# A change to a kernel

A Trainium2 kernel in raw Bass. Each change is traced through the code before it is run; then its result is given, and at the end why.

## The inputs

From the reference program:

~~~python
D_MODEL = 1024
BATCH = 1
SEQ = 1024
DEPTH = 1
DEC_BATCH = 8
DEC_SEQ = 1
PAST_LEN = 8192
PAGE_SIZE = 128
MLA_HEADS = 8
MLA_NOPE = 64
MLA_ROPE = 32
MLA_VDIM = 64
Q_LORA = 384
KV_LORA = 256
HG_HEADS = 4
HG_DK = 128
HG_DV = 128
HG_CHUNK = 32
MLA_WIDTH = MLA_HEADS * MLA_VDIM
HG_QK = HG_HEADS * HG_DK
HG_WIDTH = HG_HEADS * HG_DV
MIX_WIDTH = MLA_WIDTH + HG_WIDTH
OFF_CKV = Q_LORA
OFF_KR = OFF_CKV + KV_LORA
OFF_HG = OFF_KR + MLA_ROPE
IN_COLS = OFF_HG + 2 * HG_QK + 2 * HG_WIDTH
MEM_TOKENS = 256
MEM_HEADS = 4
MEM_HDIM = 128
D_FF = 2816
CONV_W = 3
Q_BLOCK = 128
ROPE_BASE = 10000.0
EPS = 1e-6
kernel_name = 'hybrid_mla_hgrn2_decode_step'
~~~

The reference program's inputs, by name, type and shape:

~~~text
x_prompt: float32 [1, 1024, 1024]
x_sample: float32 [8, 1, 1024]
mem_prompt: float32 [1, 256, 1024]
cache_ckv: float32 [1, 640, 128, 256]
cache_krope: float32 [1, 640, 128, 32]
page_table: int32 [8, 64]
cache_mem_k: float32 [1, 8, 256, 4, 128]
cache_mem_v: float32 [1, 8, 256, 4, 128]
state_hgrn: float32 [1, 8, 4, 128, 128]
state_conv: float32 [1, 8, 2, 2816]
norm_mix: float32 [1, 1024]
w_in: float32 [1, 1024, 2720]
norm_q: float32 [1, 384]
norm_kv: float32 [1, 256]
w_uq: float32 [1, 384, 8, 96]
w_uk: float32 [1, 256, 8, 64]
w_uv: float32 [1, 256, 8, 64]
hg_lb_raw: float32 [2, 512]
norm_hg: float32 [1, 128]
w_out: float32 [1, 1024, 1024]
norm_memx: float32 [1, 1024]
norm_mem: float32 [1, 1024]
w_mq: float32 [1, 1024, 4, 128]
w_mk: float32 [1, 1024, 4, 128]
w_mv: float32 [1, 1024, 4, 128]
w_mo: float32 [1, 4, 128, 1024]
norm_ffn: float32 [1, 1024]
w_up: float32 [1, 1024, 5632]
conv_w: float32 [1, 3, 2816]
conv_b: float32 [1, 2816]
w_down: float32 [1, 2816, 1024]
norm_final: float32 [1024]
~~~

## The kernel

This version passes the check below. Parts that the changes do not touch are left out, as marked.

~~~python
from contextlib import ExitStack
import numpy as np
import concourse.bass as bass
from concourse import mybir
ALU = mybir.AluOpType
ACT = mybir.ActivationFunctionType
AX = mybir.AxisListType.X
F32 = mybir.dt.float32
F32R = mybir.dt.float32r
I32 = mybir.dt.int32
U32 = mybir.dt.uint32
P = 128
# ... lines 13 to 16 left out
NS = 8
# ... lines 18 to 21 left out
NPG = 64
H = 8
NOPE, ROPE, VD = 64, 32, 64
QK = NOPE + ROPE
QL, KVL = 384, 256
KQ, KV = QL // P, KVL // P
# ... lines 28 to 46 left out
GP = 16
NG = NPG // GP
GT = NS * NG
# ... lines 50 to 52 left out
def build_program(nc, i, o):
    ctx = ExitStack()
    with ctx:
# ... lines 56 to 71 left out
        ident = keep("ident", [P, P])
        causal = keep("causal", [P, P])
        hmask = keep("hmask", [P, P], U32)
        ones = keep("ones", [P, P])
        sel = keep("sel", [P, 8])
# ... lines 77 to 84 left out
        small = keep("small", [P, 128])
        idx = keep("idx", [P, GT], I32)
# ... lines 87 to 102 left out
        PS = ctx.enter_context(nc.psum_tensor("PS", [P, 8, 512], F32))
# ... lines 104 to 113 left out
        (cqr, ckvT, trig, cqh, cql) = place(
            B0 + HG * TT * 4, B1, ("cqr", [P, KQ, TT], F32), ("ckvT", [P, KV, TT], F32), ("trig", [P, TT], F32),
# ... lines 116 to 118 left out
        ckh, ckl0 = place(R1, Q0, ("ckh", [P, KV, TT], F32R), ("ckl0", [P, TT], F32R))
        Pr = place(R1, Q0, *[(f"Pr{n}", [P, T], F32) for n in range(2)])
        PT0, = place(R1 + KV * TT * 4, Q0, ("PT0", [P, NT, P], F32))
        MO, V, PT1 = place(Q0, B1, ("MO", [P, 4, TT], F32), ("V", [P, NT, 512], F32), ("PT1", [P, NT, P], F32))
        V1 = Q0 + 4 * TT * 4
        kro, ckvos = place(V1 + 16384, B1, ("kro", [P, NT + 1, ROPE], F32), ("ckvos", [NS, KVL], F32))
        ckvo, = place(S0, S0 + 2 * 4128, ("ckvo", [P, NT, KVL], F32))
        PTr = [PT0, PT1]
        qT, kT = place(A0, A1, ("qT", [P, H, TT], F32), ("kT", [P, H, TT], F32))
        cos4, sin4, ropeA = (at(n, [P, TT], F32, A0 + (H + 4 + k) * TT * 4) for k, n in enumerate(("cos4", "sin4", "ropeA")))
        ckl1 = at("ckl1", [P, TT], F32R, A0 + (2 * H - 1) * TT * 4)
        ropeB, ckl = RB1, [ckl0, ckl1]
        wuv = at("wuv", [P, KV, 512], F32, S0 + 3 * 4128)
# ... lines 132 to 138 stand in the diff
        KPT = at("KPT", [P, KSLOTS, 1024], F32, W0)
        KRT = at("KRT", [P, 2, 512], F32, W0 + KSLOTS * 4096)
        wukT = at("wukT", [P, H, KVL], F32, R1)
# ... lines 142 to 154 stand in the diff
        qm, MKT, MV = place(A0, A1, ("qm", [P, MH, TT], F32), ("MKT", [P, MH, MT], F32), ("MV", [P, 2, ME], F32))
        M0 = A0 + MH * TT * 4 + 8192
        mraw0, mraw1, memT, mh, ml, mvT = place(M0, A1, ("mraw0", [P, D], F32), ("mraw1", [P, D], F32), ("memT", [P, KD, MT], F32),
                                                ("mh", [P, KD, MT], F32R), ("ml", [P, KD, MT], F32R), ("mvT", [P, MH, MT], F32))
        mraw = [mraw0, mraw1]
# ... lines 160 to 174 left out
        def sem(name):
            return ctx.enter_context(nc.semaphore(name))
        psum_full = {"d": sem("dense_full"), "r": sem("rec_full")}
        freed = {n: sem(f"freed_{n}") for n in ("v", "s", "rv", "rs")}
        ident_in, consts_in = sem("ident_in"), sem("consts_in")
        x_in = [sem(f"x_in{n}") for n in range(4)]
        w_in_sem = [sem(f"w_in{n}") for n in range(2)]
        w_hi_done, w_split = sem("w_hi_done"), sem("w_split")
        hi_done, lo_done, sq_done, ss_done = sem("hi_done"), sem("lo_done"), sem("sq_done"), sem("ss_done")
        rstd_new, rstd_raw = sem("rstd_new"), sem("rstd_raw")
        vstep, sstep, pstep = sem("vstep"), sem("sstep"), sem("pstep")
        pg_new = sem("pg_new")
        sb_in, sb_out, hst_out = sem("sb_in"), sem("sb_out"), sem("hst_out")
        lb_diff, lb_exp = sem("lb_diff"), sem("lb_exp")
        f_raw, g_raw = sem("f_raw"), sem("g_raw")
        f_exp, f_den, f_rec, f_sig, f_new, f_log = [sem(n) for n in ("f_exp", "f_den", "f_rec", "f_sig", "f_new", "f_log")]
        b_new, b_exp, b_nexp, chain_new = [sem(n) for n in ("b_new", "b_exp", "b_nexp", "chain_new")]
        gate_new, g_exp, g_den, g_rec, qk_new = [sem(n) for n in ("gate_new", "g_exp", "g_den", "g_rec", "qk_new")]
        o_sq, o_ms, o_rstd = sem("o_sq"), sem("o_ms"), sem("o_rstd")
        os_ms, os_rstd, os_new = sem("os_ms"), sem("os_rstd"), sem("os_new")
        ones_set = sem("ones_set")
        wuk_in, qs_new, qz_new = sem("wuk_in"), sem("qs_new"), sem("qz_new")
# ... lines 197 to 203 stand in the diff
        sk_in, sv_in = [sem(f"sk_in{n}") for n in range(2)], sem("sv_in")
        qs_set, prod_done, s_max, s_exp, s_new2 = sem("qs_set"), sem("prod_done"), sem("s_max"), sem("s_exp"), sem("s_new2")
        ab_new, conv_new, conv_exp, act_new, act_hi, act_lo = [sem(n) for n in ("ab_new", "conv_new", "conv_exp", "act_new", "act_hi", "act_lo")]
        tail_out = sem("tail_out")
        y_out = [sem(f"y_out{n}") for n in range(4)]
        cs_out = sem("cs_out")
        trig_in, wuv_in, ckv_out, kr_out = sem("trig_in"), sem("wuv_in"), sem("ckv_out"), sem("kr_out")
        kv_sq, kv_sum, kv_new, kv_hi, kv_lo, krT_new = [sem(n) for n in ("kv_sq", "kv_sum", "kv_new", "kv_hi", "kv_lo", "krT_new")]
        trig4_in, cq_new, q_new, krk_new = sem("trig4_in"), sem("cq_new"), sem("q_new"), sem("krk_new")
        p_max, p_new = sem("p_max"), sem("p_new")
        uses, nth, last_of = {}, {"d": 0, "r": 0, "v": 0, "s": 0, "rv": 0, "rs": 0}, {}
        def use(key, banks, by):
            before = [last_of[b] for b in banks if b in last_of]
            stream = "r" if by[0] == "r" else "d"
            nth[stream] += 1
            nth[by] += 1
            uses[key] = (nth[stream], banks, by, nth[by], before, stream)
            for b in banks:
                last_of[b] = (by, nth[by])
# ... lines 223 to 231 left out
        def full(eng, key):
            eng.wait_ge(psum_full[uses[key][5]], uses[key][0])
        def emptied(eng, key):
            eng.wait_ge(freed[uses[key][2]], uses[key][3])
        def bank(key, n=0):
            return PS[:, uses[key][1][n], :]
        def chunks(key, lo=0, hi=P, n=CH):
            b = uses[key][1]
            return PS[lo:hi, b[0]:b[0] + NCH, 0:n]
# ... lines 241 to 256 left out
        for c in range(KV):
            job(("ckv", c), KD, [(0, cols(w_in, OFF_CKV + c * P, OFF_CKV + (c + 1) * P))])
        job("kr", KD, [(0, cols(w_in, OFF_KR - NOPE, OFF_KR + ROPE)), (96, cols(w_in, OFF_KR + 16, OFF_KR + 32)),
# ... lines 260 to 345 left out
        for p2 in range(2, H // 2):
# ... lines 347 to 349 left out
        for p2 in range(H // 2):
# ... lines 351 to 356 left out
        units = [(q, h) for q in range(NT) for h in range(H)]
# ... lines 358 to 363 left out
                use(("pt", u, half), [4 + half], "sv"[half])
            if n + 2 < len(units):
                plan_s(units[n + 2])
            if u[1] % 2:
                use(("po", u[0], u[1] // 2), [6 + u[1] // 2 % 2], "s")
# ... lines 369 to 374 stand in the diff
        plan_parts(0)
        use(("ps", 0), [4], "s")
        for g in range(GT):
# ... lines 378 to 391 stand in the diff
            if h in (1, 2):
                for half in range(2):
                    use(("mx", h - 1, half), [6 + half], "sv"[half])
            use_dense(("mq", h))
            if h == 0:
# ... lines 397 to 441 left out
        def load_weight(sp, j):
            if j >= 2:
                sp.wait_ge(w_split, j - 1)
            if j in (job_no[("out", 0)], job_no[("out", 1)]):
                full(sp, ("pp", GT - 1, 1))
# ... lines 447 to 462 left out
        def _(sp):
            sp.dma_start(ident[:, :], i["ident"]).then_inc(ident_in, 16)
# ... lines 465 to 478 left out
            sp.dma_start(OTMP[0:GT, 0, 0:GP].bitcast(I32), i["page_table"].rearrange("b (g j) -> (b g) j", j=GP)).then_inc(consts_in, 16)
# ... lines 480 to 483 left out
            for j in range(2, len(jobs)):
# ... lines 485 to 494 left out
                if j == job_no[("uk", H // 2 - 1)]:
                    sp.wait_ge(rstd_new, 3)
                    sp.dma_start(wuk[:, :, :], cols(w_uk, 0, H * NOPE)).then_inc(wuk_in, 16)
# ... lines 498 to 513 left out
                if j == job_no[("us", 1)]:
                    sp.wait_ge(rstd_new, 3)
                    sp.dma_start(wuv[:, :, :], cols(w_uv, 0, H * VD)).then_inc(wuv_in, 16)
# ... lines 517 to 522 left out
            for n in range(4):
                sp.wait_ge(y_out[n], 16 * len(range(n, NT + 1, 4)))
            for sm, n in ((sb_out, HG), (hst_out, HG), (ckv_out, 2), (kr_out, 2), (mk_out, 1), (mv_out, 1), (tail_out, 2), (cs_out, 1)):
                sp.wait_ge(sm, 16 * n)
        def sequence_values(eng, step, b):
            eng.wait_ge(seq_wd, b + 1)
# ... lines 529 to 535 stand in the diff
            def step(ins):
                steps[0] += 1
                ins.then_inc(pstep, 1)
                gp.wait_ge(pstep, steps[0])
            def split_weight(j):
                k = jobs[j][1]
# ... lines 542 to 550 left out
            def load_pages(g):
                if g == 0:
                    emptied(gp, "idx")
                full(gp, ("go", g - 4) if g >= 4 else ("po", NT - 1, H // 2 - 1))
# ... lines 555 to 558 left out
            gp.memset(ones[:, :], 1.0).then_inc(ones_set, 1)
            gp.memset(eps[:, :], EPS).then_inc(ones_set, 1)
            for j in range(len(jobs)):
                if j == job_no[("out", 0)]:
                    for g in range(GT):
                        load_pages(g)
                        if g >= NG and g % NG == NG - 1:
                            sequence_values(gp, step, g // NG - 1)
                split_weight(j)
        @block.tensor
        def _(pe):
            def begin(key):
                for by, n in uses[key][4]:
                    pe.wait_ge(freed[by], n)
            def end(ins, stream="d"):
                ins.then_inc(psum_full[stream], 1)
            def dense(name, hi, lo, ready, n=CH, m=P, order=None, tile=lambda t: t, then=lambda t: None):
                j, k = job_no[name], jobs[job_no[name]][1]
                begin(name)
                pe.wait_ge(w_split, j + 1)
                wh, wl = wtile(whi, j), wtile(wlo, j)
                for t in order or range(k):
                    ready(t)
                    first, last = (order or range(k))[0], (order or range(k))[-1]
                    for c in range(len(uses[name][1])):
# ... lines 584 to 588 left out
                    if t == last:
                        end(ins)
# ... lines 591 to 605 left out
            def turn(key, tiles):
                begin(key)
                at_ = 0
                for tile in tiles:
                    w = tile.shape[0]
                    ins = pe.transpose(bank(key)[0:tile.shape[1], at_:at_ + w], tile, ident[0:w, 0:w])
                    at_ += w
                end(ins, uses[key][5])
# ... lines 614 to 651 left out
            def hg_out(h, half):
# ... lines 653 to 656 left out
                for n in range(4):
                    c0 = n * P
                    pe.matmul(bank(key)[:, c0:c0 + P], AT[:, half, n, :], vtok[:, 4 * half + n, :], start=True, stop=False,
                              skip_group_check=True)
# ... lines 661 to 740 left out
            for n in range(NT):
# ... lines 742 to 748 left out
                elif n == 4:
                    begin("kro")
                    for m in range(NT):
                        ins = pe.transpose(bank("kro")[:, m * ROPE:m * ROPE + ROPE], trig[96:P, m * P:m * P + P], ident[96:P, 96:P])
                    end(ins)
                elif n == 5:
                    turn("ckvs", [ckvT[:, c, T:TT] for c in range(KV)])
                elif n == 6:
                    begin("krs")
                    end(pe.transpose(bank("krs")[0:NS, 0:ROPE], trig[96:P, T:TT], ident[96:P, 96:P]))
            def attention_scores(u):
                q, h = u
                key = ("S", u)
                begin(key)
# ... lines 763 to 767 left out
                end(ins)
            def turn_probabilities(n, u):
# ... lines 770 to 772 left out
                for half in range(halves):
                    turn(("pt", u, half), [Pr[n % 2][:, m * P:m * P + P] for m in range(4 * half, min(q + 1, 4 * half + 4))])
            def attention_values(n, u):
                q, h = u
                key = ("po", q, h // 2)
                begin(key)
                for m in range(q + 1):
                    for hh in range(2):
# ... lines 781 to 785 left out
                        ins = pe.matmul(PS[r:r + 64, uses[key][1][0], 0:P], V[:, m, c:c + VD], PTr[hh][:, m, :],
                                        start=(m == 0), stop=(m == q), skip_group_check=True)
                end(ins)
            emptied(pe, ("uk", H // 2 - 1))
# ... lines 790 to 800 left out
            for n in range(4):
                turn(("wk", n), [wuk[:, c, (2 * n + hh) * NOPE:(2 * n + hh + 1) * NOPE] for hh in range(2) for c in range(KV)])
            begin("qlat")
            for n in range(4):
                emptied(pe, ("wk", n))
            for c in range(KV):
                for h in range(H):
# ... lines 808 to 813 stand in the diff
                pe.wait_ge(kr_turned, g + 1)
                for r in range(4):
                    q4 = slice(32 * r, 32 * r + 32)
                    pe.matmul(PS[0:H, r, :], qr[q4, b, :], kr[q4, :], start=True, stop=False, skip_group_check=True,
                              tile_position=(32 * r, 0))
                for n in range(4):
                    pe.wait_ge(kp_turned, 4 * g + n + 1)
                    kp = KPT[:, (4 * g + n) % KSLOTS, :]
                    for l in range(2):
                        s = 2 * n + l + 1
                        j = 32 * (s % 4)
                        for r in range(4):
                            q4 = slice(32 * r, 32 * r + 32)
                            ins = pe.matmul(PS[j:j + H, r, :], qlatR[q4, 2 * n + l, b, :], kp[q4, l * 512:l * 512 + 512],
                                            start=(s < 4), stop=(s > 4), skip_group_check=True, tile_position=(32 * r, j))
                            if n == 3 and l == 1 and r % 2:
                                end(ins)
# ... lines 831 to 834 left out
            def sum_scores(g):
                key = ("ps", g)
                begin(key)
                for r in range(4):
                    emptied(pe, ("pp", g, r // 2))
                    for j in range(4):
                        ins = pe.matmul(PS[32 * j:32 * j + 32, uses[key][1][0], r * P:r * P + P], sel32[:, :],
                                        pieces[:, r, j * P:j * P + P], start=(r == 0), stop=(r == 3), skip_group_check=True)
                end(ins)
            def turn_weights(g):
                emptied(pe, ("ps", g))
                turn(("gpt", g), [Ps[g % 2][:, n * P:n * P + P] for n in range(4)])
            def group_values(g):
                key = ("go", g)
                begin(key)
# ... lines 850 to 855 stand in the diff
                end(ins)
            pe.wait_ge(part_zero, 1)
            part_scores(0)
            sum_scores(0)
            for g in range(GT):
                if g + 1 < GT:
# ... lines 862 to 890 stand in the diff
                for c in range(KV):
                    ins = pe.matmul(bank("oT")[:, p2 * 16:p2 * 16 + 16], wuv[:, c, p2 * P:p2 * P + P], lat[:, c, :, 2 * p2:2 * p2 + 2],
                                    start=(c == 0), stop=(c == KV - 1))
            end(ins)
            order = [4, 5, 6, 7, 0, 1, 2, 3]
            for c in range(KD):
                dense(("out", c), CHi, CLo, lambda t: pe.wait_ge(cat_lo, order.index(t) + 1), order=order)
            def memory_turns(h, t):
                if (h, t) == (1, 0):
                    sample_sums("memx")
                elif (h, t) in ((1, 1), (2, 0)):
                    pe.wait_ge(mem_in, 32)
                    for half in range(2):
                        turn(("mx", h - 1, half), [mraw[h - 1][:, (4 * half + k) * P:(4 * half + k + 1) * P] for k in range(4)])
# ... lines 905 to 910 left out
            begin("stat_mem")
            end(pe.matmul(bank("stat_mem")[:, 0:MT], ones[:, :], SS[:, 0:MT], start=True, stop=True))
# ... lines 913 to 915 left out
            for m in range(2):
                emptied(pe, ("mk", MH - 1))
                turn(("mko", m), [MKT[:, h, m * P:m * P + P] for h in range(MH)])
            for m in range(2):
                emptied(pe, ("mv", MH - 1))
                turn(("mvt", m), [mvT[:, h, m * P:m * P + P] for h in range(MH)])
            begin("qs")
            for h in range(MH):
                ins = pe.transpose(bank("qs")[0:NS, h * P:h * P + P], qm[:, h, T:TT], ident[:, :])
            end(ins)
            def memory_scores(n):
                q, hp = munits[n]
                key = ("ms", n)
                begin(key)
# ... lines 930 to 932 left out
                end(ins)
            memory_scores(0)
            memory_scores(1)
            for n, (q, hp) in enumerate(munits):
                pe.wait_ge(m_new, n + 1)
                turn(("mpt", n), [Pm[n % 2][:, hh, m * P:m * P + P] for hh in range(2) for m in range(2)])
# ... lines 939 to 941 left out
                begin(key)
# ... lines 943 to 1010 left out
        def _(act):
            steps = [0]
            def step(ins):
                steps[0] += 1
                ins.then_inc(sstep, 1)
                act.wait_ge(sstep, steps[0])
            def rstd_rows(key, out, width):
# ... lines 1018 to 1025 left out
                act.activation(out, out, ACT.Exp, scale=-0.5).then_inc(freed["s"], 1)
            def rstd_columns(stage, out, width, between=lambda: None):
# ... lines 1028 to 1030 left out
                act.activation(SS[:, 0:T], PS[:, b:b + 2, :].rearrange("p b n -> p (b n)"), ACT.Identity, bias=eps[:, 0:1], scale=1.0 / width).then_inc(freed["s"], 1)
# ... lines 1032 to 1034 left out
                act.activation(SS[:, T:TT], bank(key)[:, 0:NS], ACT.Identity, bias=eps[:, 0:1], scale=1.0 / width).then_inc(freed["s"], 1)
                emptied(act, key)
                step(act.activation(out, SS[:, :], ACT.Ln))
                act.activation(out, out, ACT.Exp, scale=-0.5).then_inc(rstd_raw, 1)
            def rstd(out, src, width, done):
                step(act.activation(out, src, ACT.Ln, bias=eps[0:out.shape[0], 0:1], scale=1.0 / width))
                act.activation(out, out, ACT.Exp, scale=-0.5).then_inc(done, 1)
# ... lines 1042 to 1052 left out
            for n in range(NT + 1):
                if n == 4:
                    act.wait_ge(lb_diff, 1)
                    act.activation(lbt[:, 4:12], lbt[:, 4:12], ACT.Exp).then_inc(lb_exp, 1)
# ... lines 1057 to 1059 left out
                act.activation(XT[:, 0:4, n * P:n * P + w], bank(key)[:, 0:4 * w].rearrange("p (k t) -> p k t", k=4),
                               ACT.Copy).then_inc(freed["s"], 1)
# ... lines 1062 to 1065 left out
            def turned_out(h, name, half, dst):
                key = (name, h, half)
                full(act, key)
                act.activation(dst[:, 4 * half:4 * half + 4, :].rearrange("p n v -> p (n v)"), bank(key), ACT.Copy).then_inc(freed["rs"], 1)
            def update_out(h, half, c):
# ... lines 1071 to 1074 left out
                act.activation(U[:, c, :, :].rearrange("p n v -> p (n v)"), bank(key), ACT.Copy).then_inc(freed["rs"], 1)
# ... lines 1076 to 1088 left out
            def reciprocal_seed(out, den, ready, done, n):
                act.wait_ge(ready, n)
                step(act.activation(out, den, ACT.Ln))
                act.activation(out, out, ACT.Exp, scale=-1.0).then_inc(done, 1)
            for h in range(HG + 1):
# ... lines 1094 to 1098 left out
                if here:
                    act.wait_ge(f_raw, h + 1)
                    act.activation(t0[:, :], t0[:, :], ACT.Exp, scale=-1.0).then_inc(f_exp, 1)
# ... lines 1102 to 1114 left out
                if here:
# ... lines 1116 to 1118 left out
                    act.activation(v0[:, :], HGO[:, h, :], ACT.Exp, scale=-1.0).then_inc(g_exp, 1)
                if h:
                    update_out(r, 1, 2), update_out(r, 1, 3)
                if here:
                    act.wait_ge(b_new, h + 1)
                    act.activation(t2[:, 0:T], t0[:, 0:T], ACT.Exp).then_inc(b_exp, 1)
                    act.activation(t0[:, 0:T], t0[:, 0:T], ACT.Exp, scale=-1.0).then_inc(b_nexp, 1)
# ... lines 1126 to 1150 left out
            def nope_out(p2):
# ... lines 1152 to 1154 left out
                act.activation(by3(qT[0:NOPE, 2 * p2 + 1, :]), chunks(key, 64, P), ACT.Copy, scale=SCALE).then_inc(freed["s"], 1)
# ... lines 1156 to 1159 left out
            def keys_out(p2):
# ... lines 1161 to 1163 left out
                act.activation(by3(kT[0:NOPE, 2 * p2 + 1, :]), chunks(key, 64, P), ACT.Copy).then_inc(freed["s"], 1)
# ... lines 1165 to 1176 left out
            rope_keys(range(4, H)).then_inc(krk_new, 1)
            full(act, "kro")
            act.activation(kro[:, 0:NT, :].rearrange("p n r -> p (n r)"), bank("kro")[:, 0:NT * ROPE], ACT.Copy).then_inc(freed["s"], 1)
            full(act, "krs")
            act.activation(kro[0:NS, NT, :], bank("krs")[0:NS, 0:ROPE], ACT.Copy).then_inc(freed["s"], 1)
# ... lines 1182 to 1187 left out
            def exp_scores(n, u):
# ... lines 1189 to 1193 left out
                b0 = uses[("S", u)][1][0]
                act.activation(Pr[n % 2][:, 0:w], PS[:, b0:b0 + 2, :].rearrange("p b k -> p (b k)")[:, 0:w], ACT.Exp,
                               bias=small[:, 96 + n % 4:97 + n % 4], accum_out=small[:, 100 + n % 4:101 + n % 4]).then_inc(freed["s"], 1)
# ... lines 1197 to 1199 left out
            for n, u in enumerate(units):
# ... lines 1201 to 1208 left out
                act.activation(PTr[n % 2][:, 0:m, :].rearrange("p m q -> p (m q)"), bank(("pt", u, 0))[:, 0:m * P], ACT.Copy).then_inc(freed["s"], 1)
                if n + 2 < len(units):
                    exp_scores(n + 2, units[n + 2])
                if h % 2:
                    key = ("po", q, h // 2)
                    full(act, key)
                    act.activation(MO[:, h // 2, q * P:q * P + P], bank(key)[:, 0:P], ACT.Copy).then_inc(freed["s"], 1)
            def copy_out(key, out, src):
                full(act, key)
                act.activation(out, src, ACT.Copy).then_inc(freed["s"], 1)
            for n in (0, 2):
                copy_out(("wk", n), wukT[0:NOPE, 2 * n:2 * n + 2, :].rearrange("p h l -> p (h l)"), bank(("wk", n))[0:NOPE, :])
            def parts_out(g):
                for half in range(2):
                    copy_out(("pp", g, half), pieces[:, 2 * half:2 * half + 2, :], PS[:, 2 * half:2 * half + 2, :])
            def group_exp(g):
# ... lines 1225 to 1227 left out
                act.activation(Ps[g % 2][:, :].rearrange("p (t r c) -> p r t c", t=4, r=4),
                               bank(("ps", g)).rearrange("p (r t c) -> p r t c", t=4, r=4), ACT.Exp, bias=nmax[:, g:g + 1], accum_out=lsum[:, g:g + 1])\
                   .then_inc(freed["s"], 1)
            def sequence_weights(b):
                act.wait_ge(seq_w, b + 1)
                act.wait_ge(seq_l, b)
                if b:
                    act.wait_ge(seq_o, b)
                act.activation(wgt, nmax[:, NG * b:NG * b + NG], ACT.Exp, bias=nmS[:, b:b + 1], scale=-1.0).then_inc(seq_wd, 1)
            parts_out(0)
            group_exp(0)
            for g in range(GT):
                full(act, ("gpt", g))
                if g >= 2:
                    full(act, ("go", g - 2))
# ... lines 1243 to 1248 stand in the diff
                if g + 1 < GT:
# ... lines 1250 to 1259 stand in the diff
                if t == 0:
                    emptied(act, "oT")
                src = MO[:, t, :] if t < 4 else HGO[:, t - 4, :]
                act.activation(CHi[:, t, :], src, ACT.Copy).then_inc(cat_hi, 1)
            split_and_square("memx", 8, XT, BH, lambda k: emptied(act, ("out", k)), KD)
# ... lines 1265 to 1279 left out
            def memory_exp(n):
# ... lines 1281 to 1283 left out
                for hh in range(2):
                    c = 2 * (n % 4) + hh
                    ins = act.activation(Pm[n % 2][:, hh, :], bank(("ms", n))[:, hh * MT:hh * MT + MT], ACT.Exp,
                                         bias=small[:, c:c + 1], accum_out=small[:, 8 + c:9 + c])
                ins.then_inc(freed["s"], 1)
# ... lines 1289 to 1300 left out
            act.activation(scr[0:32, :], bank("sct")[0:32, 0:MT], ACT.Exp, bias=small[0:32, 40:41],
                           accum_out=small[0:32, 41:42]).then_inc(freed["s"], 1)
# ... lines 1303 to 1308 left out
            for f in range(NF):
                act.wait_ge(conv_new, f + 1)
                act.activation(cu[:, :], cu[:, :], ACT.Exp, scale=-1.0).then_inc(conv_exp, 1)
# ... lines 1312 to 1325 left out
            act.activation(small[0:NS, NT:NT + 1], small[0:NS, NT:NT + 1], ACT.Exp, scale=-0.5).then_inc(freed["s"], 1)
            emptied(act, "rtok")
            act.wait_ge(tail_out, 32)
            for n in range(NT + 1):
# ... lines 1330 to 1334 left out
                act.activation(yst[n % 4][0:w, 0:512], bank(key)[0:w, :], ACT.Copy, scale=small[0:w, n:n + 1]).then_inc(freed["s"], 1)
        @block.vector
        def _(ve):
            steps = [0]
            def step(ins):
                steps[0] += 1
                ins.then_inc(vstep, 1)
                ve.wait_ge(vstep, steps[0])
            def bc(ap, axis, n):
                shape = list(ap.shape)
                return ap.unsqueeze(axis).broadcast_to(shape[:axis] + [n] + shape[axis:])
            taken = {"v": 0, "rv": 0}
            def take(ins, by="v"):
                taken[by] += 1
                ins.then_inc(freed[by], 1)
            def take_now(ins, by="v"):
                take(ins, by)
                ve.wait_ge(freed[by], taken[by])
# ... lines 1353 to 1360 left out
            ve.tensor_copy(SB[0:GT, 0, :].rearrange("g (a b) -> g a b", b=8), bc(OTMP[0:GT, 0, 0:GP].bitcast(I32), 2, 8)).then_inc(pg_new, 1)
# ... lines 1362 to 1379 left out
            def split_and_sum(gain, src, hi, lo, n, before=lambda k: None):
                w = src.shape[2]
                for k in range(n):
# ... lines 1383 to 1389 left out
                    if k:
# ... lines 1391 to 1393 left out
                        ve.tensor_tensor(SS[:, 0:w], SS[:, 0:w], SQ[:, 0:w], ALU.add).then_inc(ss_done, 1)
# ... lines 1395 to 1400 left out
            def refine(key, r, w=TT):
# ... lines 1402 to 1409 left out
                ve.scalar_tensor_tensor(out=r, in0=var, scalar=1.5, in1=r, op0=ALU.add, op1=ALU.mult).then_inc(rstd_new, 1)
# ... lines 1411 to 1416 left out
            def hg_denominator(h, t, ready, done):
                ve.wait_ge(ready, h + 1)
                ve.tensor_scalar(t[:, :], t[:, :], EMAX, 1.0, ALU.min, ALU.add).then_inc(done, 1)
# ... lines 1420 to 1441 left out
            def hg_keys(h):
# ... lines 1443 to 1448 left out
                ve.tensor_tensor(t2[:, 0:T].rearrange("p (c t) -> p c t", t=CK), t1[:, 0:T].rearrange("p (c t) -> p c t", t=CK),
                                 bc(dec[:, :], 2, CK), ALU.mult).then_inc(qk_new, 1)
# ... lines 1451 to 1474 left out
            def hg_mean_square(h, half):
                ve.wait_ge(o_sq, 2 * h + half + 1)
                ve.tensor_reduce(smp[:, 16:20], AT[:, half, :, :], AX, ALU.add).then_inc(o_ms, 1)
# ... lines 1478 to 1500 left out
            def hg_sample_out(h):
# ... lines 1502 to 1508 left out
                ve.tensor_reduce(OTMP[0:NS, 2, 0:1], OTMP[0:NS, 1, :], AX, ALU.add).then_inc(os_ms, 1)
# ... lines 1510 to 1571 left out
            for k in range(1, KQ):
# ... lines 1573 to 1576 left out
                ve.tensor_tensor(SS[:, :], SS[:, :], SQ[:, :], ALU.add).then_inc(ss_done, 1)
# ... lines 1578 to 1588 left out
            ve.tensor_tensor(SS[:, :], SS[:, :], SQ[:, :], ALU.add).then_inc(kv_sum, 1)
# ... lines 1590 to 1615 left out
            emptied(ve, ("un", H // 2 - 1))
            ve.tensor_copy(small[:, 0:16].rearrange("p (c b) -> p c b", c=KV), ckvT[:, :, T:TT])
            ve.tensor_copy(small[96:P, 16:24], trig[96:P, T:TT])
            step(ve.tensor_copy(small[0:QK, 24:88].rearrange("p (h b) -> p h b", h=H), qT[0:QK, :, T:TT]))
            for n in range(NT):
                full(ve, ("v", n))
                take(ve.tensor_copy(V[:, n, :], bank(("v", n))))
                if n < 4:
                    key = ("ckvo", 2 * n)
                    full(ve, key)
                    take(ve.tensor_copy(ckvo[:, 2 * n:2 * n + 2, :].rearrange("p n l -> p (n l)"), bank(key)))
                elif n == 5:
                    full(ve, "ckvs")
                    take(ve.tensor_copy(ckvos[:, :], bank("ckvs")[0:NS, 0:KVL]))
            def softmax_max(n, u):
# ... lines 1631 to 1634 left out
                b0 = uses[key][1][0]
                diagonal = PS[:, b0 + q // 4, (q % 4) * P:(q % 4 + 1) * P]
                step(ve.tensor_tensor(diagonal, diagonal, causal[:, :], ALU.add))
                ve.tensor_reduce(small[:, 96 + n % 4:97 + n % 4], PS[:, b0:b0 + 2, :].rearrange("p b k -> p (b k)")[:, 0:w], AX, ALU.max,
                                 negate=True).then_inc(p_max, 1)
            def softmax_scale(n, u):
                w = (u[0] + 1) * P
                emptied(ve, ("S", u))
                step(ve.reciprocal(small[:, 104 + n % 4:105 + n % 4], small[:, 100 + n % 4:101 + n % 4]))
                ve.tensor_scalar(Pr[n % 2][:, 0:w], Pr[n % 2][:, 0:w], small[:, 104 + n % 4:105 + n % 4], None, ALU.mult).then_inc(p_new, 1)
# ... lines 1645 to 1647 left out
            for n, u in enumerate(units):
                q, h = u
                if q >= 4:
# ... lines 1651 to 1654 left out
                    take(ve.tensor_copy(PTr[n % 2][:, 4:q + 1, :].rearrange("p m q -> p (m q)"), bank(key)[:, 0:(q - 3) * P]))
# ... lines 1656 to 1659 left out
            full(ve, ("po", NT - 1, H // 2 - 1))
            ve.tensor_reduce(sel32[:, :], ident[:, :].rearrange("p (j h) -> p h j", j=4), AX, ALU.add)
            for r in range(4):
                ve.tensor_copy(qr[32 * r:32 * r + 32, :, :], small[64:96, 24:88].rearrange("p (h b) -> p b h", h=H))
            ve.tensor_copy(krs0, small[96:P, 16:24]).then_inc(qz_new, 1)
            for n in (1, 3):
                full(ve, ("wk", n))
                take(ve.tensor_copy(wukT[0:NOPE, 2 * n:2 * n + 2, :].rearrange("p h l -> p (h l)"), bank(("wk", n))[0:NOPE, :]))
            full(ve, "qlat")
            for a in range(4):
                for r in range(4):
# ... lines 1671 to 1676 stand in the diff
                ve.wait_ge(page_in[g % 4], 32 * (g // 4 + 1))
                if g >= 2:
                    full(ve, ("pp", g - 2, 1))
                ve.transpose(KRT[:, g % 2, :], rk[g % 4][:, :, :].rearrange("p t r -> p (t r)")).then_inc(kr_turned, 1)
            def turn_key_pair(g, n):
# ... lines 1682 to 1689 left out
            def group_max(g):
                full(ve, ("ps", g))
                ve.tensor_reduce(nmax[:, g:g + 1], bank(("ps", g)), AX, ALU.max, negate=True).then_inc(g_max, 1)
                if g % NG == NG - 1:
                    b = g // NG
                    ve.wait_ge(g_max, g + 1)
                    ve.tensor_reduce(nmS[:, b:b + 1], nmax[:, NG * b:NG * b + NG], AX, ALU.min).then_inc(seq_w, 1)
# ... lines 1697 to 1703 stand in the diff
            for g in range(GT):
                if g + 1 < GT:
                    turn_rope_keys(g + 1)
                    for n in range(3):
                        turn_key_pair(g + 1, n)
                if g and g % NG == 0:
                    sequence_total(g // NG - 1)
# ... lines 1711 to 1747 stand in the diff
            take(ve.tensor_copy(MO[64:P, :, T:TT], oT[64:P, 1, :, :]))
            for n in range(KD):
                t = (n + 4) % KD
                src = MO[:, t, :] if t < 4 else HGO[:, t - 4, :]
                ve.wait_ge(cat_hi, n + 1)
                ve.tensor_tensor(CLo[:, t, :], src, CHi[:, t, :], ALU.subtract).then_inc(cat_lo, 1)
            def residual(name):
                def add(k):
                    key = (*name, k)
                    full(ve, key)
                    take_now(ve.tensor_tensor(by3(XT[:, k, :]), chunks(key), by3(XT[:, k, :]), ALU.add))
                return add
            split_and_sum(8, XT, BH, BL, KD, residual(("out",)))
            refine("stat_memx", RB1)
            def queries_out(h):
                key = ("mq", h)
                full(ve, key)
                take(ve.scalar_tensor_tensor(out=by3(qm[:, h, :]), in0=chunks(key), scalar=MSCALE, in1=by3(RB1[:, :]), op0=ALU.mult, op1=ALU.mult))
            queries_out(0)
            for m in range(2):
# ... lines 1768 to 1771 left out
                take(ve.tensor_copy(memT[:, 4:8, m * P:m * P + P], bank(key).rearrange("p (k t) -> p k t", k=4)))
# ... lines 1773 to 1776 left out
            for name, dst in (("mk", MKT), ("mv", mvT)):
                for h in range(MH):
                    key = (name, h)
                    full(ve, key)
                    take(ve.tensor_tensor(dst[:, h, :], bank(key)[:, 0:MT], RB2[:, 0:MT], ALU.mult))
            full(ve, "qs")
            take_now(ve.tensor_copy(QS[0:NS, :], bank("qs")[0:NS, :]))
            ve.tensor_copy(OH[0:NS, :, :], bc(ident[0:NS, 0:NS], 2, P)).then_inc(qs_set, 1)
            def memory_max(n):
                full(ve, ("ms", n))
                c = 2 * (n % 4)
                ve.tensor_reduce(small[:, c:c + 2], bank(("ms", n)).rearrange("p (h m) -> p h m", h=2), AX, ALU.max, negate=True).then_inc(m_max, 1)
            memory_max(0)
            memory_max(1)
            def memory_scale(n):
                c = 2 * (n % 4)
                emptied(ve, ("ms", n))
                step(ve.reciprocal(small[:, 16 + c:18 + c], small[:, 8 + c:10 + c]))
                ve.tensor_tensor(Pm[n % 2][:, :, :], Pm[n % 2][:, :, :], bc(small[:, 16 + c:18 + c], 2, MT), ALU.mult).then_inc(m_new, 1)
            memory_scale(0)
            for n, (q, hp) in enumerate(munits):
# ... lines 1798 to 1804 left out
                if n % 2 == 0:
# ... lines 1806 to 1809 left out
                    ve.tensor_reduce(sc[:, :, MH * b:MH * b + MH], prod[:, :, :].rearrange("p t (h e) -> p t h e", h=MH), AX, ALU.add).then_inc(prod_done, 1)
                    ve.wait_ge(prod_done, b + 1)
            full(ve, "sct")
            ve.tensor_reduce(small[0:32, 40:41], bank("sct")[0:32, 0:MT], AX, ALU.max, negate=True).then_inc(s_max, 1)
            emptied(ve, "sct")
            step(ve.reciprocal(small[0:32, 42:43], small[0:32, 41:42]))
            ve.tensor_scalar(scr[0:32, :], scr[0:32, :], small[0:32, 42:43], None, ALU.mult).then_inc(s_new2, 1)
# ... lines 1817 to 1896 left out
    ins, outs = {}, {}
    for name, a in arrays.items():
        ins[name] = nc.dram_tensor(f"in_{name}_dram", a.shape, mybir.dt.from_np(a.dtype), kind="ExternalInput").ap()
# ... lines 1900 to 1904 left out
~~~

## The check

Each version is built for the chip and then run in the instruction-level simulator with its race detector on. The run must end, and the outputs must be finite and agree with the reference within bounds. A version can fail by a data race, a semaphore race, a deadlock, NaN or inf, wrong values, a read of memory that it has not written, or a refusal by the build. The simulator fills memory that was never written with NaN and refuses most reads of bytes that still belong to an earlier tile.

## Change 1, to the kernel above

~~~diff
--- before.py
+++ after.py
@@ -132,7 +132,7 @@
         wuk = at("wuk", [P, KV, 512], F32, S0 + 2 * 4128)
         rc0, rk0, rc1, rk1, rc2, rk2, Oacc, qlat, qr, sel32 = place(
             A0, A1, *[x for n in range(3) for x in ((f"rc{n}", [P, GP, KVL], F32), (f"rk{n}", [P, GP, ROPE], F32))],
-            ("Oacc", [P, NS, KVL], F32), ("qlat", [P, KV, NS, H], F32), ("qr", [P, NS, H], F32), ("sel32", [P, 32], F32))
+            ("Oacc", [P, NS, KVL + 4], F32), ("qlat", [P, KV, NS, H], F32), ("qr", [P, NS, H], F32), ("sel32", [P, 32], F32))
         pieces, qlatR, rk3 = place(R1, Q0, ("pieces", [P, 4, 512], F32), ("qlatR", [P, 2 * KV * 2, NS, H], F32), ("rk3", [P, GP, ROPE], F32))
         rc3, Og = place(V1, B1, ("rc3", [P, GP, KVL], F32), ("Og", [P, NG, KVL], F32))
         rc, rk = [rc0, rc1, rc2, rc3], [rk0, rk1, rk2, rk3]
@@ -142,13 +142,16 @@
         Ps = place(S0, S0 + 4128, *[(f"Ps{n}", [P, 512], F32) for n in range(2)])
         PTs = place(S0 + 2 * 4128, S0 + 3 * 4128, *[(f"PTs{n}", [P, 4, P], F32) for n in range(2)])
         dsm = at("dsm", [P, TT], F32, S0 + 4128)
-        nmax, lsum, nmS, Lseq, wgt, fac = (dsm[:, a:b] for a, b in ((0, 32), (32, 64), (64, 72), (72, 80), (80, 84), (88, 96)))
+        nmax, lsum, nmS, wgt, fac = (dsm[:, a:b] for a, b in ((0, 32), (32, 64), (64, 72), (80, 84), (88, 96)))
         lprod = dsm[:, 96:100]
-        nMx, snew, wnew, expd = dsm[0:NS, 104:136], dsm[0:NS, 136:144], dsm[0:NS, 168:176], dsm[0:NS, 200:328]
+        nMx, snew, wnew, expd = dsm[0:NS, 104:136], dsm[0:NS, 136:144], dsm[0:NS, 168:200], dsm[0:NS, 200:328]
         sprod = dsm[0:NS, 328:392].rearrange("p (b h) -> p b h", b=NS)
-        LS, WD = dsm[:, 584:648], dsm[0:NS, 648:712]
+        ckvN = dsm[0:NS, 392:392 + KVL + 1]
         lat = dsm[:, 712:840].rearrange("p (c b h) -> p c b h", c=KV, b=NS)
-        ltmp = dsm[:, 840:968].rearrange("p (c b h) -> p c b h", c=KV, b=NS)
+        linv = dsm[:, 1008:1010]
+        selF, selW = Ps[0][:, 0:256].rearrange("p (b h) -> p b h", b=NS), Ps[0][:, 256:384].rearrange("p (g h) -> p g h", g=NG)
+        WD = Ps[1][0:NS, 0:256].rearrange("p (b h) -> p b h", b=NS)
+        latN = PTs[0][:, :, :].rearrange("p n k -> p (n k)").rearrange("p (k l) -> p k l", k=2)
         krs0 = dsm[0:ROPE, 968:976]
         CHi, CLo = place(A0, A1, ("CHi", [P, KD, TT], F32R), ("CLo", [P, KD, TT], F32R))
         BH, BL = place(B0, B1, ("BH", [P, KD, TT], F32R), ("BL", [P, KD, TT], F32R))
@@ -197,7 +200,7 @@
         page_in = [sem(f"page_in{n}") for n in range(4)]
         part_zero, kr_turned, kp_turned, kp_used = [sem(n) for n in ("part_zero", "kr_turned", "kp_turned", "kp_used")]
         g_max, seq_w, seq_wd, seq_l, seq_o = sem("g_max"), sem("seq_w"), sem("seq_wd"), sem("seq_l"), sem("seq_o")
-        c_new, c_exp, c_diff, c_fac, ls_new, lat_new = [sem(n) for n in ("c_new", "c_exp", "c_diff", "c_fac", "ls_new", "lat_new")]
+        c_new, c_exp, c_diff, c_fac, sel_new, lat_one, lat_new = [sem(n) for n in ("c_new", "c_exp", "c_diff", "c_fac", "sel_new", "lat_one", "lat_new")]
         cat_hi, cat_lo = sem("cat_hi"), sem("cat_lo")
         mem_in, mk_out, mv_out = sem("mem_in"), sem("mk_out"), sem("mv_out")
         m_max, m_new, om_hi = sem("m_max"), sem("m_new"), sem("om_hi")
@@ -369,6 +372,8 @@
         for n in range(4):
             use(("wk", n), [n], "sv"[n % 2])
         use("qlat", [4], "v")
+        use("snew", [6], "v")
+        use("ckvn", [7], "v")
         def plan_parts(g):
             use(("pp", g, 0), [0, 1], "s")
             use(("pp", g, 1), [2, 3], "s")
@@ -378,14 +383,15 @@
             use(("gpt", g), [7], "s")
             if g + 1 < GT:
                 plan_parts(g + 1)
+            else:
+                use("m1", [0], "v")
+                use("m2", [1], "v")
             use(("go", g), [6], "s")
             if g + 1 < GT:
                 use(("ps", g + 1), [4 + (g + 1) % 2], "s")
-        use("m1", [0], "v")
-        use("snew", [1], "v")
-        use("m2", [2], "v")
-        use("fin", [3], "v")
-        use("oT", [4], "v")
+        use("fin", [2, 3], "v")
+        use("lt", [4], "v")
+        use("oT", [5], "v")
         for c in range(KD):
             use_dense(("out", c))
         for h in range(MH):
@@ -529,7 +535,7 @@
             emptied(eng, ("go", NG * b + NG - 1))
             step(eng.tensor_tensor(Og[:, :, :], Og[:, :, :], wgt.unsqueeze(2).broadcast_to([P, NG, KVL]), ALU.mult))
             step(eng.tensor_tensor(Og[:, 0:2, :], Og[:, 0:2, :], Og[:, 2:4, :], ALU.add))
-            eng.tensor_tensor(Oacc[:, b, :], Og[:, 0, :], Og[:, 1, :], ALU.add).then_inc(seq_o, 1)
+            eng.tensor_tensor(Oacc[:, b, 0:KVL], Og[:, 0, :], Og[:, 1, :], ALU.add).then_inc(seq_o, 1)
         @block.gpsimd
         def _(gp):
             steps = [0]
@@ -808,6 +814,13 @@
                     ins = pe.matmul(bank("qlat")[:, c * 64 + h * NS:c * 64 + h * NS + NS], wukT[0:NOPE, h, c * P:c * P + P],
                                     small[0:NOPE, 24 + h * NS:24 + h * NS + NS], start=True, stop=True)
             end(ins)
+            begin("snew")
+            emptied(pe, "qlat")
+            for c in range(KV):
+                pe.matmul(bank("snew")[0:NS, 0:64], small[:, 8 * c:8 * c + 8], qlat[:, c, :, :].rearrange("p b h -> p (b h)"),
+                          start=(c == 0), stop=False, skip_group_check=True)
+            end(pe.matmul(bank("snew")[0:NS, 0:64], krs0, qr[0:ROPE, :, :], start=False, stop=True, skip_group_check=True))
+            turn("ckvn", [small[:, 8 * c:8 * c + 8] for c in range(KV)])
             def part_scores(g):
                 begin(("pp", g, 0)), begin(("pp", g, 1))
                 b, kr = g // NG, KRT[:, g % 2, :]
@@ -850,6 +863,9 @@
                 emptied(pe, ("gpt", g))
                 k = uses[key][1][0]
                 for n in range(4):
+                    if (g, n) == (GT - 1, 2):
+                        pe.wait_ge(c_diff, 1)
+                        turn("m2", [expd])
                     for j in range(4):
                         ins = pe.matmul(PS[32 * j:32 * j + 32, k, 0:KVL], PTs[g % 2][:, n, 32 * j:32 * j + 32], rc[g % 4][:, 4 * j + n, :],
                                         start=(n == 0), stop=(n == 3), skip_group_check=True)
@@ -862,29 +878,25 @@
                     part_scores(g + 1)
                 else:
                     turn_weights(g)
+                    pe.wait_ge(seq_w, NS)
+                    turn("m1", [nmS])
                 group_values(g)
                 if g + 1 < GT:
                     sum_scores(g + 1)
-            pe.wait_ge(seq_o, NS)
-            turn("m1", [nmS])
-            begin("snew")
-            for c in range(KV):
-                pe.matmul(bank("snew")[0:NS, 0:64], small[:, 8 * c:8 * c + 8], qlat[:, c, :, :].rearrange("p b h -> p (b h)"),
-                          start=(c == 0), stop=False, skip_group_check=True)
-            end(pe.matmul(bank("snew")[0:NS, 0:64], krs0, qr[0:ROPE, :, :], start=False, stop=True, skip_group_check=True))
-            pe.wait_ge(c_diff, 1)
-            turn("m2", [expd])
-            pe.wait_ge(ls_new, 1)
+            pe.wait_ge(sel_new, 1)
+            pe.wait_ge(seq_o, NS - 1)
             begin("fin")
-            fin = bank("fin")
-            pe.matmul(fin[:, 0:64], ones[:, :], LS, start=True, stop=False, skip_group_check=True)
-            pe.matmul(fin[:, 0:64], ones[0:NS, :], WD, start=False, stop=True, skip_group_check=True)
-            pe.matmul(fin[:, 64:128], ones[0:NS, :], WD, start=True, stop=True, skip_group_check=True)
-            for c in range(KV):
-                for b in range(NS):
-                    ins = pe.matmul(fin[:, P + c * 64 + b * H:P + c * 64 + b * H + H], Oacc[:, b, c * P:c * P + P], sel[:, :],
-                                    start=True, stop=True, skip_group_check=True)
+            for b in range(NS):
+                r, k = 32 * (b % 4), uses["fin"][1][b // 4]
+                pe.matmul(PS[r:r + 32, k, 0:KVL + 1], selF[:, b, :], Oacc[:, b, 0:KVL + 1], start=True, stop=False, skip_group_check=True)
+                if b == NS - 1:
+                    emptied(pe, ("go", GT - 1))
+                    for g in range(NG):
+                        pe.matmul(PS[r:r + 32, k, 0:KVL], selW[:, g, :], Og[:, g, :], start=False, stop=False, skip_group_check=True)
+                ins = pe.matmul(PS[r:r + 32, k, 0:KVL + 1], WD[:, b, :], ckvN, start=False, stop=True, skip_group_check=True)
             end(ins)
+            pe.wait_ge(lat_one, 1)
+            turn("lt", [latN[:, k, c * P:c * P + P] for k in range(2) for c in range(KV)])
             pe.wait_ge(lat_new, 1)
             begin("oT")
             for p2 in range(H // 2):
@@ -1243,6 +1255,11 @@
                 copy_out(("gpt", g), PTs[g % 2][:, :, :].rearrange("p n k -> p (n k)"), bank(("gpt", g)))
                 if g + 1 < GT:
                     parts_out(g + 1)
+                else:
+                    act.wait_ge(c_new, 1)
+                    act.activation(wnew[:, 0:H], wnew[:, 0:H], ACT.Exp).then_inc(c_exp, 1)
+                    act.wait_ge(c_diff, 2)
+                    act.activation(fac, fac, ACT.Exp).then_inc(c_fac, 1)
                 if g % NG == 0 and g:
                     act.wait_ge(seq_o, g // NG)
                 copy_out(("go", g), Og[:, g % NG, :], bank(("go", g))[:, 0:KVL])
@@ -1250,10 +1267,6 @@
                     group_exp(g + 1)
                     if g % NG == NG - 2:
                         sequence_weights(g // NG)
-            act.wait_ge(c_new, 1)
-            act.activation(wnew, wnew, ACT.Exp).then_inc(c_exp, 1)
-            act.wait_ge(c_diff, 2)
-            act.activation(fac, fac, ACT.Exp).then_inc(c_fac, 1)
             full(act, "oT")
             for n in range(KD):
                 t = (n + 4) % KD
@@ -1671,6 +1684,14 @@
                     ve.tensor_copy(qlatR[32 * r:32 * r + 32, a::4, :, :],
                                    bank("qlat")[32 * a:32 * a + 32, 0:P].rearrange("p (c h b) -> p c b h", c=KV, h=H))
             take_now(ve.tensor_copy(qlat[:, :, :, :], bank("qlat")[:, 0:P].rearrange("p (c h b) -> p c b h", c=KV, h=H)))
+            full(ve, "snew")
+            take_now(ve.tensor_tensor(sprod, bank("snew")[0:NS, 0:64].rearrange("p (b h) -> p b h", b=NS), bc(ident[0:NS, 0:NS], 2, H), ALU.mult))
+            step(ve.tensor_reduce(snew, sprod.rearrange("p b h -> p h b"), AX, ALU.add))
+            full(ve, "ckvn")
+            take(ve.tensor_copy(ckvN[:, 0:KVL], bank("ckvn")[0:NS, 0:KVL]))
+            ve.memset(ckvN[:, KVL:KVL + 1], 1.0)
+            ve.memset(Oacc[:, NS - 1, 0:KVL], 0.0)
+            step(ve.memset(wnew, 0.0))
             emptied(ve, ("wk", 2))
             ve.memset(PS[:, 0:4, :], 0.0).then_inc(part_zero, 1)
             def turn_rope_keys(g):
@@ -1697,7 +1718,7 @@
             def sequence_total(b):
                 ve.wait_ge(seq_wd, b + 1)
                 step(ve.tensor_tensor(lprod, lsum[:, NG * b:NG * b + NG], wgt, ALU.mult))
-                ve.tensor_reduce(Lseq[:, b:b + 1], lprod, AX, ALU.add).then_inc(seq_l, 1)
+                ve.tensor_reduce(Oacc[:, b, KVL:KVL + 1], lprod, AX, ALU.add).then_inc(seq_l, 1)
             turn_rope_keys(0)
             for n in range(4):
                 turn_key_pair(0, n)
@@ -1711,37 +1732,33 @@
                 group_max(g)
                 if g + 1 < GT:
                     turn_key_pair(g + 1, 3)
-            sequence_total(NS - 1)
-            ve.wait_ge(seq_l, NS)
-            sequence_values(ve, step, NS - 1)
             full(ve, "m1")
             step(ve.tensor_reduce(nMx, bank("m1")[0:NS, 0:P].rearrange("p (j h) -> p h j", j=4), AX, ALU.min))
-            take(ve.tensor_copy(expd[:, 0:1], nMx[:, 0:1]))
-            full(ve, "snew")
-            take_now(ve.tensor_tensor(sprod, bank("snew")[0:NS, 0:64].rearrange("p (b h) -> p b h", b=NS), bc(ident[0:NS, 0:NS], 2, H), ALU.mult))
-            step(ve.tensor_reduce(snew, sprod.rearrange("p b h -> p h b"), AX, ALU.add))
-            step(ve.scalar_tensor_tensor(out=nMx[:, 0:H], in0=snew, scalar=-1.0, in1=nMx[:, 0:H], op0=ALU.mult, op1=ALU.min))
-            ve.tensor_tensor(wnew, snew, nMx[:, 0:H], ALU.add).then_inc(c_new, 1)
+            take_now(ve.scalar_tensor_tensor(out=nMx[:, 0:H], in0=snew, scalar=-1.0, in1=nMx[:, 0:H], op0=ALU.mult, op1=ALU.min))
             ve.tensor_copy(expd.rearrange("p (j h) -> p j h", j=4), bc(nMx, 1, 4)).then_inc(c_diff, 1)
+            ve.tensor_tensor(wnew[:, 0:H], snew, nMx[:, 0:H], ALU.add).then_inc(c_new, 1)
+            sequence_total(NS - 1)
             full(ve, "m2")
             take_now(ve.tensor_tensor(fac, bank("m2")[:, 0:NS], nmS, ALU.subtract))
             ve.tensor_copy(lprod[:, 0:1], fac[:, 0:1]).then_inc(c_diff, 1)
+            ve.wait_ge(c_exp, 1)
+            ve.tensor_tensor(WD, bc(wnew, 1, NS), bc(ident[0:NS, 0:NS], 2, 32), ALU.mult)
             ve.wait_ge(c_fac, 1)
-            ve.wait_ge(c_exp, 1)
-            step(ve.tensor_tensor(Oacc[:, :, :], Oacc[:, :, :], bc(fac, 2, KVL), ALU.mult))
-            step(ve.tensor_tensor(Lseq, Lseq, fac, ALU.mult))
-            ve.tensor_tensor(WD.rearrange("p (b h) -> p b h", b=NS), bc(wnew[:, 0:H], 1, NS), bc(ident[0:NS, 0:NS], 2, H), ALU.mult)
-            ve.tensor_tensor(LS.rearrange("p (b h) -> p b h", b=NS), bc(Lseq, 2, H), bc(sel[:, :], 1, NS), ALU.mult).then_inc(ls_new, 1)
+            step(ve.tensor_tensor(selF, bc(sel32[:, :], 1, NS), bc(fac, 2, 32), ALU.mult))
+            ve.wait_ge(seq_l, NS)
+            ve.tensor_tensor(selW, bc(selF[:, NS - 1, :], 1, NG), bc(wgt, 2, 32), ALU.mult).then_inc(sel_new, 1)
             full(ve, "fin")
-            fin = bank("fin")
+            fin = PS[:, uses["fin"][1][0]:uses["fin"][1][0] + 2, :]
+            step(ve.reciprocal(linv.unsqueeze(2), fin[:, :, KVL:KVL + 1]))
+            take(ve.tensor_tensor(latN, fin[:, :, 0:KVL], bc(linv, 2, KVL), ALU.mult))
+            ve.wait_ge(freed["v"], taken["v"])
+            ve.tensor_copy(lprod[:, 0:1], linv[:, 0:1]).then_inc(lat_one, 1)
+            full(ve, "lt")
             for c in range(KV):
-                ins = ve.tensor_tensor(ltmp[:, c, :, :], fin[:, 64:P].rearrange("p (b h) -> p b h", b=NS), bc(small[:, 8 * c:8 * c + 8], 2, H), ALU.mult)
-            step(ins)
-            ve.tensor_tensor(lat.rearrange("p c b h -> p (c b h)"), fin[:, P:2 * P], ltmp.rearrange("p c b h -> p (c b h)"), ALU.add)
-            take_now(ve.reciprocal(LS, fin[:, 0:64]))
-            for c in range(KV):
-                ins = ve.tensor_tensor(lat[:, c, :, :], lat[:, c, :, :], LS.rearrange("p (b h) -> p b h", b=NS), ALU.mult)
-            ins.then_inc(lat_new, 1)
+                ins = ve.tensor_copy(lat[:, c, :, :].rearrange("p (k j) h -> p k j h", k=2),
+                                     bank("lt").rearrange("p (k c j h) -> p c k j h", k=2, c=KV, j=4)[:, c, :, :, 0:H])
+            take_now(ins)
+            ve.tensor_copy(lprod[:, 0:1], linv[:, 0:1]).then_inc(lat_new, 1)
             full(ve, "oT")
             oT = bank("oT")[:, 0:64].rearrange("p (q b e) -> p e q b", q=4, b=NS)
             ve.tensor_copy(MO[0:64, :, T:TT], oT[0:64, 0, :, :])
~~~

### Trace

1. Hunks in order.
 - Layout: `Oacc` rows grow from 256 to 260 columns. `Lseq`, `LS`, `ltmp` go, and `WD` moves. `wnew` widens to 168:200. `ckvN` is dsm 392:649 and `linv` 1008:1010. `selF`, `selW` sit in `Ps[0]`, `WD` in `Ps[1]`, `latN` in `PTs[0]`.
 - Semaphores: `ls_new` goes; `sel_new` and `lat_one` come.
 - PSUM plan: `snew` [6] and `ckvn` [7] after `qlat`; `m1` [0] and `m2` [1] inside the last group; `fin` [2, 3], `lt` [4], `oT` [5].
 - GpSimd: `sequence_values` writes `Oacc[:, b, 0:KVL]`.
 - Tensor: early `snew` and `ckvn`, `m2` inside `group_values(31)`, a new `fin`, then `lt`.
 - Scalar: the two Exp calls move into trip g=31.
 - Vector: early `sprod`, `snew`, `ckvN` and memsets; a new tail; `sequence_values(ve, ...)` is removed.

2. Space in A0..A1. Three times (16384 + 2048) gives 55296. `Oacc` is 8·260·4 = 8320, `qlat` 512, `qr` 256, `sel32` 128: together 64512 bytes. `CHi` and `CLo` place 2·8·4128 = 66048 bytes in the same range (T=1024, TT=1032). It fits. `linv` ends at 1010 of 1032. `selF` and `selW` fill 384 of 512, and `latN` uses exactly 512.

3. Do the ends on the tensor queue follow the plan? Plan: wk, qlat, snew, ckvn, pp 0, ps 0, then per g: gpt g, pp g+1, go g, ps g+1. For g=31 it is gpt, m1, m2, go, then fin, lt, oT. The code runs `turn_weights(31)`, `turn("m1")`, `group_values(31)` with `m2` ended before n=2, and go ended after n=3. Then come fin (one `end(ins)`), lt and oT. The numbers match.

4. Do the Vector takes follow the "v" order? wk1, wk3, qlat, snew (`take_now` on `sprod`), ckvn (`take`), m1 (`take_now` on `nMx`), m2 (`fac`), fin (`latN`), lt (`take_now(ins)`), oT. They match. No "v" take lies inside Vector's group loop; `group_max` takes nothing. The Scalar "s" order is unchanged.

5. Can the tail deadlock? `pe.wait_ge(seq_w, NS)` needs `group_max(31)`, which needs ps 31, issued in trip 30. Scalar trip 30 runs `group_exp(31)` and `sequence_weights(7)`. That needs `seq_o` 7, from GpSimd at g=31 with b=6, and `seq_l` 7, from Vector at g=28.
 In trip 31 Scalar copies gpt 31 and then waits `c_new` 1. Vector gets m1, raises `c_diff` 1 and `c_new` 1, and passes `sequence_total(7)` on `seq_wd` 8. Tensor needs gpt 31 emptied, already done, and go 30 emptied from trip 30. It then meets `c_diff` 1 and emits m2. Vector raises `c_diff` to 2, Scalar exponentiates `fac`, and only then copies go 31. Nothing before that copy needs it, because `emptied(pe, ("go", GT - 1))` stands later, at b=7. The chain ends.

6. The removed eighth `sequence_values` means `seq_o` stops at 7. The printed waits are `act.wait_ge(seq_o, b)` with b at most 7, the one in trip 28 for 7, and `pe.wait_ge(seq_o, NS - 1)`. All are met.

7. Early `snew`: who writes its operands? `qr`, `krs0`, `small[:, 0:16]` and `qlat` are all Vector writes before the qlat `take_now`, and `emptied(pe, "qlat")` precedes the matmuls. The Trainium skill's TensorE page describes Vector as strict FIFO, and its VectorE page says a next op that is not held starts earlier. The last write is the awaited one, and earlier waits on the Vector queue separate most of them. The `qlatR` copies are covered by that same increment. Banks 6 and 7 last held the `po` outputs, and `begin` waits for those.

8. Are dsm bytes free that early? `ckvo` covers S0..S0+8192, so dsm elements below 1016 lie over it until its store ends. `krs0`, at 968:976, is written earlier on the same Vector queue and lies in that range on partitions 0..31, as do the new writes on partitions 0..7. The line that waits for the store stands in lines left out, so this rests partly unseen. The `Oacc[:, 7]` memset lands on old `kT[7]` bytes; `full(ve, ("po", NT - 1, H // 2 - 1))` has passed.

9. Is anything read before it is written? `wnew` 0:32 is zeroed, 0:8 is then written and exponentiated, and `WD` reads it after `c_exp`. `ckvN[:, KVL]` is set to 1.0. `Oacc[:, 7, 0:256]` is zero and column 256 comes from `sequence_total(7)`. Rows 8..31 of each quadrant stay usable: `PS[:, 0:4]` was zeroed, so their scores are 0, the maximum 0, `fac` exp(0)=1, and the sums are positive. Hence `reciprocal` over all 128 rows meets no zero, and NaN does not enter `turn("lt")`.

10. Reused `Ps` and `PTs`. `WD` overwrites `Ps[1]`, last read by `turn_weights(31)`, ahead of m1 on the tensor queue; Vector has passed `full(ve, "m1")`. `selF` and `selW` overwrite `Ps[0]`, last read in trip 30. `latN` overwrites `PTs[0]` after `full(ve, "fin")`. Each is ordered.

11. `fin` by hand. b=5 gives r=32, bank 3; b=7 gives r=96, bank 3. Each b owns one bank × quadrant, so each `start=True` clears only its own bits by the Trainium skill's PSUM page. For b=7, `selW` adds Og·wgt·fac to columns 0:256 with `start=False`, then `WD` closes with N=257, under 512. Column 256 becomes the denominator, wnew included. `sel_new` follows `WD`, `selF` (stepped) and the wait `seq_l` 8. `m2` into bank 1 does not touch the open sum in bank 6.

12. Values. `lt` columns are (k, c, j, h) with b=4k+j; `[:, c, :, :, 0:H]` lands in `lat[:, c, 4k+j, h]`, which `oT` reads. `latN` is divided by its own row's denominator first. `latN` has one PSUM input, legal for Vector. `lat_one` follows a wait on `freed["v"]`, so `latN` is finished.

13. Bank collisions. Vector reads `fin` (2, 3) while Tensor waits on `lat_one`; Scalar's last go copy is in bank 6. `lt` in 4 and `oT` in 5 wait for ps 30 and ps 31. The `act.wait_ge(c_diff, 2)` covers Vector's read of `fac` through the `lprod` copy. No overlap shows.

14. Weighing: no fault was found. The riskiest access is the early dsm writes over old `ckvo` bytes, whose closing wait is unseen but must already guard `krs0`. Next is selecting from unscaled `Og`, closed by `emptied(pe, ("go", GT - 1))`. The forecast is that the version passes.

Verdict before the run: it passes the check (chance of passing: 83 in 100).

### Result

The version passed the check. It also gave the right result on a Trainium2 chip.

## Why change 1 passed

A near version read memory that it had not written, or went out of bounds:

~~~text
RuntimeError: Attempt to read data for sbuf tensor qlat_131 (id: 88) accessed memory that's potentially conflicting with
  - kT_117 (line 58, 
~~~

From that version to this one:

~~~diff
--- before.py
+++ after.py
@@ -816,4 +816,5 @@
             end(ins)
             begin("snew")
+            emptied(pe, "qlat")
             for c in range(KV):
                 pe.matmul(bank("snew")[0:NS, 0:64], small[:, 8 * c:8 * c + 8], qlat[:, c, :, :].rearrange("p b h -> p (b h)"),
@@ -888,11 +889,9 @@
             for b in range(NS):
                 r, k = 32 * (b % 4), uses["fin"][1][b // 4]
-                if b < NS - 1:
-                    pe.matmul(PS[r:r + 32, k, 0:KVL + 1], selF[:, b, :], Oacc[:, b, 0:KVL + 1], start=True, stop=False, skip_group_check=True)
-                else:
+                pe.matmul(PS[r:r + 32, k, 0:KVL + 1], selF[:, b, :], Oacc[:, b, 0:KVL + 1], start=True, stop=False, skip_group_check=True)
+                if b == NS - 1:
                     emptied(pe, ("go", GT - 1))
-                    pe.matmul(PS[r:r + 32, k, KVL:KVL + 1], selF[:, b, :], Oacc[:, b, KVL:KVL + 1], start=True, stop=False, skip_group_check=True)
                     for g in range(NG):
-                        pe.matmul(PS[r:r + 32, k, 0:KVL], selW[:, g, :], Og[:, g, :], start=(g == 0), stop=False, skip_group_check=True)
+                        pe.matmul(PS[r:r + 32, k, 0:KVL], selW[:, g, :], Og[:, g, :], start=False, stop=False, skip_group_check=True)
                 ins = pe.matmul(PS[r:r + 32, k, 0:KVL + 1], WD[:, b, :], ckvN, start=False, stop=True, skip_group_check=True)
             end(ins)
@@ -1692,4 +1691,5 @@
             take(ve.tensor_copy(ckvN[:, 0:KVL], bank("ckvn")[0:NS, 0:KVL]))
             ve.memset(ckvN[:, KVL:KVL + 1], 1.0)
+            ve.memset(Oacc[:, NS - 1, 0:KVL], 0.0)
             step(ve.memset(wnew, 0.0))
             emptied(ve, ("wk", 2))
~~~

The easiest place to break is the moved `snew` matmul. It reads `qlat`, which Vector writes in `take_now(ve.tensor_copy(qlat[:, :, :, :], ...))`, and that copy itself needs Tensor's `qlat` result first. `begin("snew")` waits only for the last user of PSUM bank 6, so it says nothing about the SBUF tensor `qlat`. The new `emptied(pe, "qlat")` waits on `freed["v"]` for that copy.

The near version lacks that line; its other differences, in the `fin` matmuls for b=7 and in the `Oacc` memset, do not touch `qlat`. Its message names a read of `qlat_131` on memory conflicting with `kT_117`. By bytes, `qlat` starts at A0 + 55296 + 8320 = A0 + 63616 and ends at A0 + 64128, inside `kT`, which covers A0 + 33024 to A0 + 66048. The message as shown names no instruction; the reader is the `snew` matmul: it is the only printed matmul that reads `qlat` itself, and the added wait stands directly before it.

In the kernel before the change, `snew` stood after `pe.wait_ge(seq_o, NS)`, long after the copy. The deciding rule comes from the code and from the Trainium skill's overview: engines run in parallel and are ordered only by semaphores. The skill's TensorE page describes Vector as strict FIFO, so the earlier Vector copies are issued before the awaited one.

The trace in hindsight. The forecast was right. Step 7 decided it: it asked who writes the operands of the early `snew` and closed `qlat` with `emptied(pe, "qlat")`, the line the near version lacks. It did not single that out as the riskiest access in step 14.

Recounted and in agreement: 64512 and 66048 bytes in step 2, the 1016 elements of step 8, and `seq_o` stopping at 7 in step 6. Step 8 rested on an unseen wait for the `ckvo` store, and step 7 left the ordering of the earlier Vector writes at "most of them". The pass settles step 8's doubt in the simulator, and the chip run gave the right result.

To carry over. When a matmul is moved earlier, list each SBUF operand and find the wait that follows its writer; a wait that only frees the output's PSUM bank does not cover the operands.
